# A change to a kernel

A Trainium2 kernel in raw Bass. Each change is traced through the code before it is run; then its result is given, and at the end why.

## The inputs

From the reference program:

~~~python
D_MODEL = 1024
BATCH = 1
SEQ = 256
DEPTH = 2
GRID_W = 64
CTX_LEN = 256
N_MIXERS = 2
HEAD_DIM = 64
DA_HEADS = D_MODEL // (2 * HEAD_DIM)
NA_HEADS = D_MODEL // HEAD_DIM
NA_WIN_ROWS = 8
NA_WIN_COLS = 16
D_FF = ((8 * D_MODEL + 3 * 256 - 1) // (3 * 256)) * 256
ROPE_THETA = 10000.0
Q_BLOCK = 128
EPS = 1e-6
DEPTH_2 = 1
D_CONV = D_MODEL
CONV_WIDTH = 3
MLA_HEADS = 8
QK_NOPE = 128
QK_ROPE = 64
V_HEAD = 128
Q_LORA = 256
KV_LORA = 128
MEM_LEN = 256
MEM_HEADS = 4
MEM_HEAD_DIM = D_MODEL // MEM_HEADS
N_EXPERTS = 16
EXPERT_FF = 1024
CAPACITY_FACTOR = 2
IN_COLS = 3 * D_CONV + Q_LORA + KV_LORA + QK_ROPE + 2 * D_MODEL
_drawn_inputs = setup_inputs
def setup_inputs(seed=0):
    out = dict(first_inputs(seed))
    for name, value in second_inputs(seed + 1).items():
        if name != "x":
            out[name + "_2"] = value
    return out
def setup_inputs(seed=0):
    import zlib
    import numpy as np
    out = dict(_drawn_inputs(seed))
    spreads = {}
    factors = {'norm_mix': 2.88,
     'da_lambda_q1': 4.303,
     'da_lambda_k1': 8.0,
     'da_subln': 3.575,
     'na_rpb': 8.0,
     'norm_mix_g_2': 2.962,
     'conv_b_2': 5.307,
     'q_norm_g_2': 8.0,
     'kv_norm_g_2': 8.0,
     'b_gate_2': 5.979,
     'norm_mem_g_2': 8.0,
     'norm_memkv_g_2': 8.0,
     'norm_moe_g_2': 3.894,
     'norm_final_g_2': 2.828}
    for name, (base, spread) in spreads.items():
        noise = np.random.default_rng([zlib.crc32(name.encode()), seed]).standard_normal(out[name].shape)
        drawn = base * np.exp(spread * noise) if base else spread * noise
        out[name] = __import__('jax').numpy.asarray(drawn.astype(out[name].dtype))
    for name, factor in factors.items():
        out[name] = (out[name] * factor).astype(out[name].dtype)
    return out
~~~

## The kernel

This version passes the check below. Parts that the changes do not touch are left out, as marked.

~~~python
from contextlib import ExitStack
import itertools
import numpy as np
import concourse.bass as bass
from concourse import mybir
F32 = mybir.dt.float32
I32 = mybir.dt.int32
U32 = mybir.dt.uint32
ALU = mybir.AluOpType
ACT = mybir.ActivationFunctionType
AX = mybir.AxisListType
P = 128
D = 1024
KC = D // P
CTX = 256
LAT = 256
TOK = CTX + LAT
# ... lines 18 to 21 left out
HD = 64
# ... lines 23 to 25 left out
LAM_INIT = 0.8 - 0.6 * float(np.exp(-0.3 * 0))
MLA_H = 8
MEM_H = 4
# ... lines 29 to 43 stand in the diff
         ("moe", 8), ("qn", 2), ("kvn", 1), ("subln", 1), ("conv_w", 24), ("conv_b", 8),
         ("b_gate", 16), ("ada_b", 96)]
COL, _n = {}, 0
# ... lines 47 to 50 left out
_CONST = [("ident", 128), ("ones", 128), ("rot_a", 128), ("rot_b", 128), ("cos", LAT), ("sin", LAT),
          ("mask", GRID_W), ("inv", 3 * 32), ("token", 2), ("halves", 2), ("groups", NE)]
# ... lines 53 to 63 left out
        self.share, self.halves, self.plain = share, halves, plain
# ... lines 65 to 81 left out
def plan():
# ... lines 83 to 107 left out
    unit = chunk = a = d = k = pairs = 0
    for s in stages:
        s.u0, s.c0, s.a0, s.d0, s.k0 = unit, chunk, a, d, k
# ... lines 111 to 113 left out
        for _ in range(s.skip):
# ... lines 115 to 128 left out
        self.eng, self.sem, self.n = eng, sem, 0
# ... lines 130 to 133 left out
def diffusion_moe_kernel(nc, t, out):
    st = plan()
    ctx = ExitStack()
    with ctx:
        def sb(name, shape, dt=F32):
            return ctx.enter_context(nc.sbuf_tensor(name, shape, dt))
        def sem(name):
            return ctx.enter_context(nc.semaphore(name))
        ring_all = sb("ring", [P, SLOTS * WIDE + UNIT])
        ring = ring_all[:, 0:SLOTS * WIDE].rearrange("p (s n) -> p s n", s=SLOTS)
        tail = ring_all[:, SLOTS * WIDE:SLOTS * WIDE + UNIT]
        halves = sb("hT", [P, 2, KC, LAT])
        hT = halves[:, :, :, :].rearrange("p a k t -> p k a t")
        h2 = halves[:, 1]
        xn = sb("xn", [P, KC, TOK])
        big = sb("big", [P, 12288])
        aux = sb("aux", [P, 12288])
        work = sb("work", [P, 5120])
# ... lines 152 to 166 left out
        ps = ctx.enter_context(nc.psum_tensor("ps", [P, 8, 512], F32))
# ... lines 168 to 183 left out
        def mod_sums(group, part):
            at = aux[:, 6144:8192] if part else big[:, 7168:9216] if group == 3 else\
# ... lines 186 to 253 left out
        E = work[:, 0:3072].rearrange("p (b c n) -> p b c n", b=3, c=2)
        PT = work[:, 3072:5120].rearrange("p (b n) -> p b n", b=4)
        def pair_block(pair, p, g):
            if pair == 0:
                return PT[:, 2 * p + g, :].rearrange("p (e n) -> p e n", e=2)
            return xn[:, 4 * p + 2 * g:4 * p + 2 * g + 2, lat]
        def both_tiles(pair, g, e, k):
            if pair == 0:
                return work[:, 3072:5120].rearrange("p (t x n) -> p t x n", t=2, x=8)[:, :, 4 * g + 2 * e + k, :]
            return xn.rearrange("p (t x) n -> p t x n", t=2)[:, :, 2 * g + e, CTX + k * P:CTX + (k + 1) * P]
        anm = small[:, 100:104]
        head_diag = [work[:, 2048 + 512 * j:2560 + 512 * j].rearrange("p (a b) -> p a b", b=P) for j in range(2)]
# ... lines 266 to 274 stand in the diff
            over = [i for i in range(SLOTS) if (memo0 + i) % SLOTS * WIDE < (j + 1) * DOUBLE
# ... lines 276 to 293 stand in the diff
        affT = work[0:NE, 4640:4896]
        top = work[0:NE, 4896:4928]
        topi = work[0:NE, 4928:4960].bitcast(U32)
        topf = work[0:NE, 4960:4992]
        turned_top = work[0:NE, 4992:5120].rearrange("p (a h n) -> p a h n", a=2, h=2)
        spread = work[0:NE, 3072:3584]
        own = work[0:NE, 4096:4608]
        grow = aux[:, 7168:8192]
        otok = aux[:, 0:2048].rearrange("p (q d) -> p q d", q=2)
        xe = aux[:, 11264:11776].rearrange("p (k n) -> p k n", k=KC)
        token_row = aux[:, 11776:12032]
        pair_sel = aux[:, 12032:12160].rearrange("p (s n) -> p s n", s=2)
        choice = aux[:, 12160:12184].rearrange("p (g c) -> p g c", c=3)
        pair_choice = aux[:, 12184:12187]
        gx = work[:, 2048:2560].rearrange("p (h t) -> p h t", h=2)
        sg, hp = work[:, 2560:3072], work[:, 3072:3584]
# ... lines 310 to 316 stand in the diff
        s_tab = sem("second_tables_loaded")
        s_bias = sem("rpb_loaded")
        s_copies = sem("rpb_copied")
        s_biasm = sem("bias_masked")
# ... lines 321 to 326 stand in the diff
        s_chunk = sem("chunk_computed")
        s_freeA = sem("chunk_read_by_scalar")
# ... lines 329 to 331 left out
        s_part = sem("group_sums")
# ... lines 333 to 356 left out
        s_osb = sem("heads_out_in_sbuf")
# ... lines 358 to 389 left out
        s_moe = sem("moe_pe")
        s_seed = sem("tokens_in_output_sums")
        s_moeD = sem("moe_vector")
        s_moeA = sem("moe_scalar")
        s_sg = sem("expert_silu")
        s_he = sem("expert_hidden")
        s_xe = sem("expert_tokens")
# ... lines 397 to 404 left out
        s_ye = sem("expert_out_in_sbuf")
        s_scat = sem("expert_out_scattered")
# ... lines 407 to 412 stand in the diff
        s_outr = sem("output_rstd")
        s_wout = sem("weighted_output_rows")
        s_out = sem("output_stored")
        c_dve = sem("vector_steps")
        norms = [
            ("nmem", memT, memG, KC, LAT, "memkv", 0, None),
            ("n0", hT, xn[:, :, :], KC, TOK, "mix0", 0, 0),
            ("suba", xn[:, 0:4, :], xn[:, 0:4, :], 4, TOK, "subln", 2, None),
            ("subb", xn[:, 4:8, :], xn[:, 4:8, :], 4, TOK, "subln", 2, None),
            ("n1c", halves[:, 0], xn[:, :, 0:CTX], KC, CTX, "ffn0", 0, 1),
            ("n1l", h2, xn[:, :, lat], KC, LAT, "ffn0", 0, 1),
            ("n2c", halves[:, 0], xn[:, :, 0:CTX], KC, CTX, "mix1", 0, 2),
# ... lines 425 to 432 left out
        NORM, nd, na, nsq = {}, 0, 0, [0, 0]
# ... lines 434 to 440 left out
        MODS = [(0, 0), (0, 3), (1, 0), (1, 3)]
# ... lines 442 to 486 left out
        JOBS, jobs, job_groups, job_outs = {}, [], [], []
# ... lines 488 to 508 left out
        def order(s, m):
# ... lines 510 to 521 left out
        def _(sp):
            sp.dma_start(cols[:, :], t["cols"]).then_inc(s_mem, 16)
            sp.dma_start(memT, t["memT"]).then_inc(s_mem, 16)
            def stream(src, u0, off, n, width):
                full = n // SLOTS if n > 3 * SLOTS and u0 >= SLOTS else 0
                def load(i, j):
                    s = (u0 + j) % SLOTS
                    if u0 + j >= SLOTS or not isinstance(i, int):
                        sp.wait_ge(s_used, i * SLOTS + (u0 + j - SLOTS + 1))
                    sp.dma_start(ring[:, s, 0:width], src[i * SLOTS + (off + j)]).then_inc(s_land[s], 16)
                if full:
                    with sp.Fori(0, full) as i:
                        for j in range(SLOTS):
                            load(i, j)
                for j in range(full * SLOTS, n):
# ... lines 537 to 547 stand in the diff
                    sp.dma_start(cst[:, :], t["consts"]).then_inc(s_small, 16)
                    stream(t["memkv"], 1, 1, 4, UNIT)
                    sp.dma_start(halves[:, 0], t["ctxT"]).then_inc(s_x, 16)
                    sp.dma_start(h2, t["xT"]).then_inc(s_x, 16)
                    stream(t["memkv"], 5, 5, 3, UNIT)
# ... lines 553 to 606 stand in the diff
                    sp.dma_start(out[q][:, 512 * h:512 * h + 512],
                                 otok[:, q, 512 * h:512 * h + 512]).then_inc(s_out, 16)
            sp.wait_ge(s_out, 64)
        @block.gpsimd
        def _(pool):
# ... lines 612 to 616 left out
            for n in range(MOD_UNITS):
# ... lines 618 to 620 left out
                if n == MOD_EARLY:
                    pool.wait_ge(s_osb, JOBS["da"][3])
                pool.dma_start(mod_unit(n), t[f"ada{l}"][16 * g + 2 * k + part]).then_inc(s_mland[n % 3], 16)
            pool.wait_ge(s_mred, len(MOD_GROUPS))
            pool.wait_ge(s_used, st["down0h"].u0)
# ... lines 626 to 639 left out
            pool.wait_ge(s_used, st["gu1"].u0)
# ... lines 641 to 643 left out
            pool.wait_ge(s_osb, JOBS["mem"][3])
# ... lines 645 to 648 left out
        def _(pe):
            def landed(u0, i, j, per=SLOTS):
                pe.wait_ge(s_land[(u0 + j) % SLOTS], i * (16 * per // SLOTS) + 16 * ((u0 + j) // SLOTS + 1))
            def slot(u0, j):
# ... lines 653 to 658 left out
            def bank_free(s, i, c, per=0):
# ... lines 660 to 663 left out
                elif s.owner == "AD":
                    base, sm = (s.a0, s_freeA) if c % 2 == 0 else (s.d0, s_freeD)
                    pe.wait_ge(sm, i * (per // 2) + (base + c // 2 - 2 + 1))
# ... lines 667 to 672 left out
            def computed(s, c, mm):
                if s.raises(c)[0] == "used":
                    mm.then_inc(s_used, s.share[1])
                else:
                    mm.then_inc(s_chunk, 1)
            def rows(s, rhs, T, nk=KC, per_chunk=1, ready=None, between=None, straight=False):
# ... lines 679 to 682 left out
                def unit(i, j):
                    c, part = j // per_chunk, j % per_chunk
# ... lines 685 to 687 left out
                    for k in range(kper):
                        kk = part * kper + k
                        if ready and j < per_chunk:
                            pe.wait_ge(ready[0], ready[1] + kk)
                        mm = pe.matmul(ps[:, bank(s, c), 0:T], ring[:, slot(s.u0, j), k * P:(k + 1) * P], rhs(kk),
                                       start=kk == 0, stop=kk == nk - 1)
                    mm.then_inc(s_used, 1)
# ... lines 695 to 704 left out
            def seven(s, ready=None, between=None, lead=True):
                T1, T2, T3, T4 = token_sums[s.name]
                def product(m, dst, weights, tokens, first=True, last=True):
                    for k in range(4):
                        mm = pe.matmul(dst, weights[:, k * P:(k + 1) * P], tokens(k), start=first and k == 0,
                                       stop=last and k == 3)
                    return mm
                def parts(m):
                    b = pair_bank(s, m)
                    gate, up = ring[:, slot(s.u0, 2 * m), 0:UNIT], ring[:, slot(s.u0, 2 * m + 1), 0:UNIT]
                    return gate, up, ps[:, b, 0:LAT], ps[:, b + 1, 0:LAT], ps[:, b + 1, LAT:TOK], ps[:, b + 2, 0:LAT], \
                        ps[:, b + 2, LAT:TOK]
                def first(m):
                    gate, up, p1, p6, p7, p4, p5 = parts(m)
# ... lines 719 to 731 left out
                def second(m):
                    gate, up, p1, p6, p7, p4, p5 = parts(m)
# ... lines 734 to 740 left out
                def others(m):
                    gate, up, p1, p6, p7, p4, p5 = parts(m)
# ... lines 743 to 760 left out
                def last(m):
                    gate, up, p1, p6, p7, p4, p5 = parts(m)
# ... lines 763 to 778 left out
                if s.plain:
                    early, late = slice(0, CTX), lat
# ... lines 781 to 802 left out
            def seven_narrow(s, tokens, ready):
                T1, T2, T3, T4 = token_sums[s.name]
                early, later = slice(0, P), slice(P, LAT)
                tsums = 2 * list(token_sums).index(s.name)
                def product(dst, weights, moving, first=True, last=True):
                    for k in range(4):
                        mm = pe.matmul(dst, weights[:, k * P:(k + 1) * P], moving(k), start=first and k == 0,
                                       stop=last and k == 3, skip_group_check=not (first and last))
                    return mm
                def parts(m):
                    b = pair_bank(s, m)
                    gate, up = ring[:, slot(s.u0, 2 * m), 0:UNIT], ring[:, slot(s.u0, 2 * m + 1), 0:UNIT]
                    return gate, up, ps[:, b, 0:P], ps[:, b + 1, 0:P], ps[:, b + 1, P:LAT], ps[:, b + 2, 0:P], \
                        ps[:, b + 2, P:LAT]
                def first(m):
                    gate, up, p1, p6, p7, p4, p5 = parts(m)
# ... lines 819 to 829 left out
                def second(m):
                    gate, up, p1, p6, p7, p4, p5 = parts(m)
# ... lines 832 to 838 left out
                def others(m):
                    gate, up, p1, p6, p7, p4, p5 = parts(m)
# ... lines 841 to 854 left out
                def last(m):
                    gate, up, p1, p6, p7, p4, p5 = parts(m)
# ... lines 857 to 870 left out
            def seven_down(s, between):
                def tokens_of(half, sl):
                    return lambda k: hid[:, 11 * half + k, sl]
                early, late = slice(0, CTX), lat
                def product(dst, weights, tokens, first=True, last=True):
                    for k in range(11):
                        mm = pe.matmul(dst, weights(k), tokens(k), start=first and k == 0, stop=last and k == 10,
                                       skip_group_check=not (first and last))
                    return mm
# ... lines 880 to 969 left out
            def norm_sums(name):
                N = NORM[name]
# ... lines 972 to 982 left out
            def norm_stat(name, src=stats):
                N = NORM[name]
# ... lines 985 to 1279 left out
            def turn_rows(g, later):
# ... lines 1281 to 1284 left out
                else:
                    pe.wait_ge(s_freeD, st["mla"].d0 + g + 1)
# ... lines 1287 to 1310 left out
            N = NORM["nmoe"]
# ... lines 1312 to 1320 left out
            mm.then_inc(s_moe, 1)
            def turn_tokens(q):
# ... lines 1323 to 1325 left out
                mm.then_inc(s_moe, 1)
# ... lines 1327 to 1332 left out
            pe.wait_ge(s_moeD, 1)
            for q in range(2):
                mm = pe.transpose(ps[0:NE, 7, q * P:(q + 1) * P], aff[:, q, :], ident)
            mm.then_inc(s_moe, 1)
# ... lines 1337 to 1341 left out
            seed(0, 0).then_inc(s_seed, 1)
# ... lines 1343 to 1345 left out
            pe.wait_ge(s_moeD, 2)
            pe.matmul(ps[:, 5, 0:2 * CAP], ones[0:NE, :], spread[:, 0:2 * CAP], start=True, stop=True).then_inc(s_moe, 1)
# ... lines 1348 to 1354 left out
            gathered(sel[:, :, 0:2 * CAP]).then_inc(s_moe, 1)
            def other_choices():
                pe.wait_ge(s_moeD, 4)
                pe.matmul(ps[:, 5, 2 * CAP:512], ones[0:NE, :], spread[:, 2 * CAP:512], start=True, stop=True)
                which = own.rearrange("p (g e n) -> p e n g", e=2, n=CAP)
                for e in range(2):
                    for a in range(2):
                        mm = pe.matmul(ps[64 * e:64 * e + 64, 7, 8 * a:8 * a + 8],
                                       turned_top[:, a, :, :].rearrange("p h n -> p (h n)"), which[:, e, 0, :], start=True,
                                       stop=True)
                mm.then_inc(s_moe, 1)
            u0 = st["experts"].u0
            def hidden(k, e):
                return hTe[:, k % 4, 64 * e + 32 * (k // 4):64 * e + 32 * (k // 4) + 32]
            def constants():
# ... lines 1370 to 1410 stand in the diff
                mm.then_inc(s_hturn, 1)
                pe.wait_ge(s_hT, i + (pair + 1))
                if not last:
# ... lines 1414 to 1419 stand in the diff
                mm = product(i, base, 2, hidden, ahead=pair == 0)
                if pair == 0:
                    mm.then_inc(s_moe, 1)
                pe.wait_ge(s_ye, i + (pair + 1))
                pe.wait_ge(s_gx, i + (pair + 1))
                for q in range(2):
                    for h in range(2):
                        mm = pe.matmul(ps[:, 2 * q + h, :], gx[:, h, q * P:(q + 1) * P], ye, start=False, stop=False,
# ... lines 1428 to 1442 stand in the diff
                pe.matmul(ps[:, 2 * q + h, :], gx[:, 0, q * P:(q + 1) * P], (ye, ye_last)[h], start=False, stop=False,
                          skip_group_check=True).then_inc(s_lscat, 1)
# ... lines 1445 to 1454 stand in the diff
            mm.then_inc(s_lprod, 1)
            pe.wait_ge(s_ye, NE // 2)
            pe.wait_ge(s_gx, NE // 2 + 1)
            last_scatter(0, 0)
            pe.wait_ge(s_llast, 32)
# ... lines 1460 to 1464 left out
        def chunk_ready(eng, s, i, c, per=0):
            which, n = s.raises(c)
            eng.wait_ge(s_used if which == "used" else s_chunk, i * (per * s.units // s.chunks) + n)
# ... lines 1468 to 1480 left out
        def _(act):
            def squares(name, only=None):
                N = NORM[name]
# ... lines 1484 to 1488 left out
                if N["n"] and only is None:
                    act.wait_ge(s_part, N["n"])
# ... lines 1491 to 1500 left out
            def group_sums(name, dst=stats):
                N = NORM[name]
                act.wait_ge(s_part, N["n"] + 1)
# ... lines 1504 to 1511 left out
            def shift(name, ks=range(KC)):
                N = NORM[name]
                l, part = MODS[N["m"]]
                for k in ks:
                    act.wait_ge(s_nD, N["n0"] + k + 1)
                    if N["T"] == TOK:
                        act.activation(xn[:, k, 0:CTX], xn[:, k, 0:CTX], ACT.Identity,
                                       bias=mod[:, l, 8 * part + k, 0:1])
                        act.activation(xn[:, k, lat], xn[:, k, lat], ACT.Identity,
                                       bias=mod[:, l, 8 * part + k, 1:2]).then_inc(s_nA, 1)
                    else:
                        dst, c = N["dst"][:, k, :], N["cond"]
                        act.activation(dst, dst, ACT.Identity, bias=mod[:, l, 8 * part + k, c:c + 1]).then_inc(s_nA, 1)
# ... lines 1525 to 1533 left out
            def first_half(s, m, scale=1.0):
                act.wait_ge(s_p1, order(s, m) + 1)
                act.activation(second_sum[:, m % 2, :], ps[:, pair_bank(s, m), 0:LAT], ACT.Copy,
                               scale=scale).then_inc(s_p1sb, 1)
            def pair_copies(s, c0, beside=None, lead=True):
                for m in range(-2 if lead else 0, s.chunks // 2):
# ... lines 1540 to 1544 left out
                    if m >= 0:
                        act.wait_ge(s_p2, order(s, m) + 1)
# ... lines 1547 to 1567 left out
            def silu_moved(s, m):
# ... lines 1569 to 1571 left out
                gate = moved[m % 2]
# ... lines 1573 to 1608 left out
            def turned(j):
# ... lines 1610 to 1615 left out
                        act.activation(pair_block(J["pair"], J["tile"], g),
                                       ps[:, G % 2, :].rearrange("p (e n) -> p e n", e=2), ACT.Copy).then_inc(s_ptsb, 1)
# ... lines 1618 to 1621 left out
            def attention(name):
                a, b, _, _ = JOBS[name]
# ... lines 1624 to 1691 left out
            act.wait_ge(s_part, NORM["n2c"]["n"])
            for k in range(6):
                if k == 2:
                    act.wait_ge(*later_done(st["down0"], 0))
                    first_half(st["down0"], 2)
                    act.wait_ge(s_pq, 2 * order(st["down0"], 2) + 1)
# ... lines 1698 to 1729 left out
            def gates(G):
                act.wait_ge(s_freeD, group_end(G))
                for q in range(2):
                    cut = gate_rows[:, q, 512 * G:512 * G + 512]
                    act.activation(cut, cut, ACT.Sigmoid).then_inc(s_gate, 1)
# ... lines 1735 to 1759 left out
            squares("nmoe")
            group_sums("nmoe")
            act.wait_ge(s_rmax, 1)
            for q in range(2):
                ins = act.activation(aff[:, q, :], ps[:, 7, NE * q:NE * (q + 1)], ACT.Exp, scale=rs[:, q:q + 1],
                                     bias=small[:, 120 + q:121 + q], accum_out=small[:, 122 + q:123 + q])
            ins.then_inc(s_rexp, 1)
# ... lines 1767 to 1774 stand in the diff
            ins.then_inc(s_moeA, 1)
            act.wait_ge(s_moe, 6)
# ... lines 1777 to 1783 stand in the diff
                if last:
                    return
# ... lines 1786 to 1797 stand in the diff
                               accum_out=small[:, 112 + 2 * h + q:113 + 2 * h + q]).then_inc(s_ssq, 1)
            act.wait_ge(s_lprod, 1)
            act.activation(ye, ps[:, 7, :], ACT.Copy).then_inc(s_ye, 1)
# ... lines 1801 to 1812 left out
        def _(dve):
# ... lines 1814 to 1823 left out
            def weighted(name, k):
                N = NORM[name]
# ... lines 1826 to 1836 left out
            def rstd(name, n, r=rs):
                dve.wait_ge(s_stat, NORM[name]["n"] + 1)
# ... lines 1839 to 1866 left out
            def scale(name, bc, ks=None):
                N = NORM[name]
# ... lines 1869 to 1895 left out
            def mod_products(a, b):
                for n in range(a, b):
                    half, k = n // 8, n % 8
# ... lines 1899 to 1921 left out
            def gains(m, g):
                l, part = MODS[m]
# ... lines 1924 to 1960 left out
            def sum_weights(s, m, beside=None):
# ... lines 1962 to 1966 left out
                gate, up = units
# ... lines 1968 to 1975 left out
            def pair_halves(s, m, scale=None):
                b, half = pair_bank(s, m), second_sum[:, m % 2, :]
# ... lines 1978 to 1989 left out
            def pair_sums(s, c0, n, mods):
                for m in range(s.chunks // 2):
                    scale = pair_scale(s, m)
                    plus, p, half = pair_halves(s, m, scale if scale < 1 else None)
                    up = qk[:, c0 + 2 * m + 1, :].rearrange("p (a t) -> p a t", a=2)
# ... lines 1995 to 2002 left out
            def pair_products(s, beside):
# ... lines 2004 to 2006 left out
                for m in range(1, FC):
                    mods = 0 if m in (4, 13) else 1
                    plus, p, half = pair_halves(s, m)
                    up = hid[:, m, :].rearrange("p (a t) -> p a t", a=2)
# ... lines 2011 to 2023 left out
            def down_products(s):
# ... lines 2025 to 2046 left out
                def gated(c, later, src):
# ... lines 2048 to 2058 left out
                for m in range(3):
                    b, half = pair_bank(s, m), second_sum[:, m % 2, :]
# ... lines 2061 to 2116 left out
                    def product():
                        dve.wait_ge(s_gsilu, FC + m)
                        dve.wait_ge(s_up, order(s, m) + 1)
                        dve.tensor_tensor(at, at, silu_out[:, m % 2, 0:LAT], ALU.mult).then_inc(s_freeD, 1)
# ... lines 2121 to 2267 left out
            l, part = MODS[3]
# ... lines 2269 to 2304 left out
            def tile_sums_of(name):
                X, T = group_tokens[name], tile_sums[name]
# ... lines 2307 to 2332 left out
            def group_rows(G, following=False):
                name, g = groups[G]
                b, half = 3 * (G % 2), second_sum[:, G % 2, :]
                first, second = slice(512 * g, 512 * g + 256), slice(512 * g + 256, 512 * g + 512)
                def place(q, at, src):
# ... lines 2338 to 2342 left out
                    gate = gate_rows[:, q, D + at.start:D + at.stop]
# ... lines 2344 to 2412 left out
            tile_sums_of("mla")
# ... lines 2414 to 2439 left out
            dve.wait_ge(s_moe, 1)
# ... lines 2441 to 2446 left out
            dve.tensor_tensor(aff, aff, small[:, 126:128].unsqueeze(2).to_broadcast([P, 2, NE]),
                              ALU.mult).then_inc(s_moeD, 1)
            dve.wait_ge(s_moe, 3)
# ... lines 2450 to 2457 left out
            blocks = own.rearrange("p (e n) -> p e n", e=NE)
# ... lines 2459 to 2466 left out
            spread_out(0, 2).then_inc(s_moeD, 1)
            for a, v in enumerate((topf, top)):
                ins = dve.tensor_copy(turned_top[:, a, :, :], v.unsqueeze(1).to_broadcast([NE, 2, CAP]))
            ins.then_inc(s_moeD, 1)
            dve.wait_ge(s_moe, 5)
            choose(slice(0, 2 * CAP)).then_inc(s_sel, 1)
            spread_out(2, NE).then_inc(s_moeD, 1)
            dve.wait_ge(s_moe, 7)
            choose(slice(2 * CAP, 512)).then_inc(s_moeD, 1)
            dve.tensor_copy(choice[:, :, 0], ps[:, 7, 0:8])
            for h in range(2):
                ins = dve.tensor_scalar(choice[:, :, 1 + h], ps[:, 7, 8:16], const("halves")[:, h:h + 1], None,
                                        ALU.mult)
            link(ins)
            dve.wait_ge(s_moeD, 5)
# ... lines 2482 to 2491 stand in the diff
                dve.tensor_copy(pair_choice.unsqueeze(1), choice[:, bass.ds(i + pair, 1), :]).then_inc(s_pair, 1)
                dve.wait_ge(s_pair, i + (pair + 1))
                for h in range(2):
                    ins = dve.tensor_scalar(gx[:, h, :], token_row, pair_choice[:, 0:1], pair_choice[:, 1 + h:2 + h],
                                            ALU.is_equal, ALU.mult)
                ins.then_inc(s_gx, 1)
                if not last:
                    dve.wait_ge(s_gath, i + (pair + 1))
                    dve.tensor_copy(xe, ps[:, 6, :].rearrange("p (k n) -> p k n", k=KC)).then_inc(s_xe, 1)
# ... lines 2501 to 2508 stand in the diff
            def weighted_out(h, q):
                dve.wait_ge(s_ssq, 2 * h + q + 1)
                cut = slice(512 * h, 512 * h + 512)
                dve.tensor_tensor(otok[:, q, cut], ps[:, 2 * q + h, :], grow[:, cut], ALU.mult).then_inc(s_wout, 1)
# ... lines 2513 to 2524 left out
def _rope_tables(seq, first):
    f = np.float32
    if first:
        half = HD // 2
# ... lines 2529 to 2627 left out
~~~

## The check

Each version is built for the chip and then run in the instruction-level simulator with its race detector on. The run must end, and the outputs must be finite and agree with the reference within bounds. A version can fail by a data race, a semaphore race, a deadlock, NaN or inf, wrong values, a read of memory that it has not written, or a refusal by the build. The simulator fills memory that was never written with NaN and refuses most reads of bytes that still belong to an earlier tile.

## Change 1, to the kernel above

~~~diff
--- before.py
+++ after.py
@@ -29,15 +29,16 @@
 NE = 16
 CAP = 2 * LAT // NE
 SLOTS = 8
-EXPERT_SLOTS = 12
-AHEAD = 2
+EXPERT_SLOTS = 6
+AHEAD = 1
 BEHIND = 4
 UNIT = KC * P
 MOD_GROUPS = [(0, 0), (0, 1), (0, 2), (1, 0), (1, 1), (1, 2)]
 MOD_UNITS = 16 * len(MOD_GROUPS)
 MOD_FIRST, MOD_EARLY = 16, 48
-EARLY = KC
+EARLY = 4
 DOUBLE = 2 * UNIT
+FOURFOLD = 4 * UNIT
 WIDE = FC // 2 * P
 PLAIN = 6
 _COLS = [("mix0", 8), ("mix1", 8), ("ffn0", 8), ("ffn1", 8), ("final", 8), ("mix2", 8), ("mem", 8), ("memkv", 8),
@@ -266,9 +267,7 @@
         head_half = {"suba": 0, "subb": 1}
         asum, arec = small[:, 104:108], small[:, 108:112]
         first_sums = small[:, 128:160]
-        early = [big[:, j * DOUBLE:(j + 1) * DOUBLE] for j in range(6)]
-        early += [aux[:, 7168 + j * DOUBLE:7168 + (j + 1) * DOUBLE] for j in range(EARLY - len(early))]
-        expert_ring = [ring_all[:, j * DOUBLE:(j + 1) * DOUBLE] for j in range(6)]
+        early = [big[:, j * FOURFOLD:(j + 1) * FOURFOLD] for j in range(3)] + [aux[:, 7168:7168 + FOURFOLD]]
         memo0 = st["memo"].u0
         ring_needs = []
         for j in range(6):
@@ -276,18 +275,15 @@
                     and (memo0 + i) % SLOTS * WIDE + UNIT > j * DOUBLE]
             ring_needs.append((memo0 + max(over) + 1, j))
         ring_needs.sort()
-        expert_ring = [expert_ring[j] for _, j in ring_needs]
-        xn_flat = xn[:, :, :].rearrange("p k t -> p (k t)")
-        expert_ring = [halves[:, 0].rearrange("p k t -> p (k t)"), aux[:, 3072:5120]] + expert_ring\
-            + [work[:, 0:DOUBLE], xn_flat[:, 0:DOUBLE], xn_flat[:, DOUBLE:2 * DOUBLE],
-               halves[:, 1].rearrange("p k t -> p (k t)")]
+        expert_ring = [aux[:, 3072:7168]] + [ring_all[:, j * FOURFOLD:(j + 1) * FOURFOLD] for j in range(3)]\
+            + [xn[:, :, :].rearrange("p k t -> p (k t)"), halves[:, :, :, :].rearrange("p a k t -> p (a k t)")]
         assert len(expert_ring) == EXPERT_SLOTS
-        experts = {n: t[n].rearrange("(u a) p d -> u (a p d)", a=2).rearrange("u (p x) -> u p x", p=P)
+        experts = {n: t[n].rearrange("(u a) p d -> u (a p d)", a=4).rearrange("u (p x) -> u p x", p=P)
                    for n in ("gate", "up", "down")}
         turned_banks = ((4, 5), (0, 6))
         hs = aux[:, 0:2048].rearrange("p (s d) -> p s d", s=2)
         sel = aux[:, 2048:3072].rearrange("p (s n) -> p s n", s=2)
-        first_gate = aux[:, 5120:7168]
+        first_gate = work[:, 0:DOUBLE]
         second_gate = [second_sum[:, :, :].rearrange("p b n -> p (b n)"), cst[:, 512:1024], factors[:, :],
                        columns[:, :]]
         aff = work[:, 4608:4640].rearrange("p (s e) -> p s e", s=2)
@@ -310,7 +306,7 @@
         hTe = work[:, 3584:4096].rearrange("p (c n) -> p c n", c=4)
         ye = work[:, 4096:4608]
         ye_last = sg
-        unread = aux[:, 5120:7168]
+        unread = work[:, 0:DOUBLE]
         s_small = sem("small_inputs_loaded")
         s_x = sem("tokens_loaded")
         s_early = sem("early_units_landed")
@@ -321,6 +317,7 @@
         s_mem = sem("mem_loaded")
         s_land = [sem(f"unit_landed_{i}") for i in range(SLOTS)]
         s_eland = [sem(f"expert_unit_landed_{i}") for i in range(EXPERT_SLOTS)]
+        s_efirst = [sem(f"first_expert_unit_landed_{i}") for i in range(EXPERT_SLOTS)]
         s_gate0 = sem("first_gate_unit_landed")
         s_gate1 = sem("second_gate_unit_landed")
         s_used = sem("unit_used")
@@ -407,6 +404,8 @@
         s_ssq = sem("output_squares")
         s_res = sem("later_output_rows")
         s_resA = sem("first_output_rows")
+        s_second = sem("second_rows_of_last_units_landed")
+        s_third = sem("third_rows_of_last_units_landed")
         s_llast = sem("second_halves_of_last_units_landed")
         s_lprod = sem("halves_of_last_product")
         s_lscat = sem("blocks_of_last_pair_scattered")
@@ -537,11 +536,11 @@
                     load(0, j)
             def early_units(a, b):
                 for j in range(a, b):
-                    sp.dma_start(early[j], experts["down"][4 * (j % 2) + j // 2]).then_inc(s_early, 16)
+                    sp.dma_start(early[j], experts["down"][2 * (j % 2) + j // 2]).then_inc(s_early, 16)
             for s in st.values():
                 if s.name == "memo":
                     sp.wait_ge(s_used, st["mix"].u0 + 8)
-                    early_units(0, 6)
+                    early_units(0, 3)
                 if s.name == "memk":
                     stream(t["memkv"], 0, 0, 1, UNIT)
                     sp.dma_start(cond[:, :, :], t["cond"]).then_inc(s_small, 16)
@@ -553,54 +552,72 @@
                 elif s.units:
                     stream(t[s.weights[0]], s.u0, s.weights[1], s.units, s.width)
             sp.wait_ge(s_osb, JOBS["mem"][3])
-            early_units(6, EARLY)
-            sp.dma_start(first_gate, experts["gate"][0]).then_inc(s_gate0, 16)
+            early_units(3, EARLY)
             def second_gate_block(b):
-                sp.dma_start(second_gate[b], experts["gate"][4][:, 512 * b:512 * b + 512]).then_inc(s_gate1, 16)
+                a = DOUBLE + 512 * b
+                sp.dma_start(second_gate[b], experts["gate"][0][:, a:a + 512]).then_inc(s_gate1, 16)
             for b in range(3):
                 second_gate_block(b)
             u0 = st["experts"].u0
+            def half_of_first(n, h):
+                part, j = divmod(n + AHEAD, 4)
+                j = (0, 2, 3, 1)[j] if part == 0 else j
+                cut = slice(DOUBLE * h, DOUBLE * h + DOUBLE)
+                sp.dma_start(expert_ring[n][:, cut], experts[("gate", "up")[part]][2 * (j % 2) + j // 2][:, cut])\
+                  .then_inc(s_efirst[n], 16)
+            half_of_first(0, 0)
+            half_of_first(0, 1)
+            half_of_first(5, 0)
+            for need, j in ring_needs:
+                sp.wait_ge(s_used, need)
+                half_of_first(1 + j // 2, j % 2)
+            sp.wait_ge(s_part, NORM["nmoe"]["n"] + 1)
+            sp.dma_start(first_gate, experts["gate"][0][:, 0:DOUBLE]).then_inc(s_gate0, 16)
+            sp.wait_ge(s_moe, 1)
+            second_gate_block(3)
+            sp.wait_ge(s_moe, 4)
+            half_of_first(4, 0)
+            half_of_first(4, 1)
+            sp.wait_ge(s_seed, 1)
+            half_of_first(5, 1)
             def last_units(i, base, pair):
+                rows = "p (a d) -> p a d"
+                for h in range(2):
+                    cut = slice(DOUBLE * h, DOUBLE * h + DOUBLE)
+                    for e in range(2):
+                        n = base + 8 + e
+                        if h == 0:
+                            sp.wait_ge(s_used, i * 12 + (u0 + n - EXPERT_SLOTS + 1))
+                        sp.dma_start(expert_ring[n % EXPERT_SLOTS][:, cut],
+                                     experts["down"][i * 4 + 4 * pair + 2 * e][:, cut])\
+                          .then_inc(s_second if h else s_eland[n % EXPERT_SLOTS], 16)
+                for e in range(2):
+                    n = base + 10 + e
+                    sp.wait_ge(s_used, i * 12 + (u0 + n - EXPERT_SLOTS + 1))
+                    sp.dma_start(expert_ring[n % EXPERT_SLOTS][:, 0:DOUBLE],
+                                 experts["down"][i * 4 + 4 * pair + 2 * e + 1][:, 0:DOUBLE]).then_inc(s_third, 16)
                 for h in range(2):
                     for e in range(2):
-                        n = base + 22 + e
-                        if h == 0:
-                            sp.wait_ge(s_used, i * 24 + (u0 + n - EXPERT_SLOTS + 1))
+                        n = base + 10 + e
                         half = slice(512 * h, 512 * h + 512)
-                        sp.dma_start(expert_ring[n % EXPERT_SLOTS].rearrange("p (a d) -> p a d", a=2)[:, :, half],
-                                     experts["down"][i * 8 + 8 * pair + 4 * e + 3]
-                                     .rearrange("p (a d) -> p a d", a=2)[:, :, half])                          .then_inc(s_llast if h else s_eland[n % EXPERT_SLOTS], 16)
+                        sp.dma_start(expert_ring[n % EXPERT_SLOTS].rearrange(rows, a=4)[:, 2:4, half],
+                                     experts["down"][i * 4 + 4 * pair + 2 * e + 1].rearrange(rows, a=4)[:, 2:4, half])\
+                          .then_inc(s_llast if h else s_eland[n % EXPERT_SLOTS], 16)
             def pair_units(i, base, pair, parts, last=False):
                 for part, name in enumerate(parts):
-                    for j in range(8):
-                        n = 8 * part + j
-                        if base + n < 0 or last and n >= 22:
+                    for j in range(4):
+                        n = 4 * part + j
+                        if base + n < EXPERT_SLOTS and base < 0 or last and n >= 8:
                             continue
                         slot = (base + n) % EXPERT_SLOTS
-                        at = base + n if base < 0 else EXPERT_SLOTS
-                        if base + n >= EXPERT_SLOTS:
-                            sp.wait_ge(s_used, i * 24 + (u0 + base + n - EXPERT_SLOTS + 1))
-                        elif at == 0:
-                            sp.wait_ge(s_used, st["mla"].u0 + 8)
-                        elif at == 1:
-                            sp.wait_ge(s_osb, JOBS["mla"][3])
-                        elif 2 <= at < 8:
-                            sp.wait_ge(s_used, ring_needs[at - 2][0])
-                        elif at == 8:
-                            sp.wait_ge(s_part, NORM["nmoe"]["n"] + 1)
-                        elif at == 9:
-                            sp.wait_ge(s_moe, 1)
-                            second_gate_block(3)
-                            sp.wait_ge(s_moe, 4)
-                        elif at == EXPERT_SLOTS - 1:
-                            sp.wait_ge(s_seed, 1)
-                        sp.dma_start(expert_ring[slot], experts[name][i * 8 + (8 * pair + 4 * (j % 2) + j // 2)])\
+                        sp.wait_ge(s_used, i * 12 + (u0 + base + n - EXPERT_SLOTS + 1))
+                        sp.dma_start(expert_ring[slot], experts[name][i * 4 + (4 * pair + 2 * (j % 2) + j // 2)])\
                           .then_inc(s_eland[slot], 16)
             pair_units(0, -AHEAD, 0, ("gate", "up"))
             with sp.Fori(0, NE // 2 - 2) as i:
-                pair_units(i, 16 - AHEAD, 1, ("gate", "up", "down"))
-            pair_units(NE // 2 - 2, 16 - AHEAD, 1, ("gate", "up", "down"), last=True)
-            last_units(NE // 2 - 2, 16 - AHEAD, 1)
+                pair_units(i, 8 - AHEAD, 1, ("gate", "up", "down"))
+            pair_units(NE // 2 - 2, 8 - AHEAD, 1, ("gate", "up", "down"), last=True)
+            last_units(NE // 2 - 2, 8 - AHEAD, 1)
             for h in range(2):
                 for q in range(2):
                     sp.wait_ge((s_resA, s_res)[q], h + 1)
@@ -1370,41 +1387,48 @@
                 for _ in range(2):
                     pe.matmul(ps[:, 6, :], ident, cst[:, 0:512], start=True, stop=True)
             def blocks(unit):
-                return [unit[:, 512 * b:512 * b + 512] for b in range(4)]
-            def product(i, base, part, lhs, ahead=False):
-                for kk in range(4):
+                return [unit[:, 512 * b:512 * b + 512] for b in range(unit.shape[-1] // 512)]
+            PER_PART, PER_PAIR, FIRST_GATE = 4, 12, (1, 0)
+            def product(i, base, part, lhs, ahead=False, order=None):
+                first, order = order == FIRST_GATE, order or (0, 1)
+                for kk in order:
                     srcs = []
                     for e in range(2):
-                        n = base + 8 * part + 2 * kk + e
+                        n = 3 * e - 1 if first and kk == 0 else e if first else base + 4 * part + 2 * kk + e
                         if ahead:
                             srcs.append(blocks(early[2 * kk + e]))
-                        elif n == -AHEAD:
+                        elif n < 0:
                             pe.wait_ge(s_gate0, 16)
-                            srcs.append(blocks(first_gate))
-                        elif n < 0:
                             pe.wait_ge(s_gate1, 64)
-                            srcs.append(second_gate)
+                            srcs.append(blocks(first_gate) + second_gate)
+                        elif n < EXPERT_SLOTS and base < 0:
+                            pe.wait_ge(s_efirst[n], 32)
+                            srcs.append(blocks(expert_ring[n]))
                         else:
-                            pe.wait_ge(s_eland[n % EXPERT_SLOTS], i * (24 // EXPERT_SLOTS * 16)
-                                       + 16 * (n // EXPERT_SLOTS + 1))
+                            pe.wait_ge(s_eland[n % EXPERT_SLOTS], i * (12 // EXPERT_SLOTS * 16)
+                                       + 16 * (n // EXPERT_SLOTS))
                             srcs.append(blocks(expert_ring[n % EXPERT_SLOTS]))
-                    for a in range(2):
-                        k = 2 * kk + a
+                    for a in range(4):
+                        k = 4 * kk + a
                         for e in range(2):
                             for h in range(2):
                                 o = 64 * e + 32 * h
                                 mm = pe.matmul(ps[o:o + 32, (4, 5, 7)[part], :], lhs(k, e),
-                                               srcs[e][2 * a + h], start=k == 0, stop=k == KC - 1)
-                            if a and not ahead and base + 8 * part + 2 * kk + e >= 0:
+                                               srcs[e][2 * a + h], start=kk == order[0] and a == 0,
+                                               stop=kk == order[-1] and a == 3)
+                            if a == 3 and not ahead and not (first and kk == e == 0):
                                 mm.then_inc(s_used, 1)
                 return mm
-            def pair_steps(i, pair, base, last=False):
-                pe.wait_ge(s_xe, i + (pair + 1))
-                for part in range(2):
-                    if part and pair == 0:
-                        other_choices()
-                        pe.wait_ge(s_moeD, 5)
-                    product(i, base, part, lambda k, e: xe[:, k, e * CAP:(e + 1) * CAP])
+            def gathered_tokens(k, e):
+                return xe[:, k, e * CAP:(e + 1) * CAP]
+            def pair_steps(i, pair, base, last=False, gated=False):
+                if not gated:
+                    pe.wait_ge(s_xe, i + (pair + 1))
+                    product(i, base, 0, gathered_tokens, order=FIRST_GATE if pair == 0 else None)
+                if pair == 0:
+                    other_choices()
+                    pe.wait_ge(s_moeD, 5)
+                product(i, base, 1, gathered_tokens)
                 pe.wait_ge(s_he, i + (pair + 1))
                 for c in range(4):
                     mm = pe.transpose(ps[:, 6, c * P:(c + 1) * P], hp[:, c * P:(c + 1) * P], ident)
@@ -1414,6 +1438,8 @@
                     pe.wait_ge(s_psel, i + (pair + 1))
                     gathered(pair_sel).then_inc(s_gath, 1)
                 if pair == 0:
+                    pe.wait_ge(s_xe, 2)
+                    product(0, base + PER_PAIR - PER_PART, 0, gathered_tokens)
                     pe.wait_ge(s_early, 16 * EARLY)
                 if last:
                     return
@@ -1428,15 +1454,16 @@
                                        skip_group_check=True)
                 mm.then_inc(s_scat, 1)
             pair_steps(0, 0, -AHEAD)
-            with pe.Fori(0, NE // 2 - 2) as i:
-                pair_steps(i, 1, 16 - AHEAD)
-            pair_steps(NE // 2 - 2, 1, 16 - AHEAD, last=True)
+            pair_steps(0, 1, 8 - AHEAD, gated=True)
+            with pe.Fori(0, NE // 2 - 3) as i:
+                pair_steps(i, 2, 20 - AHEAD)
+            pair_steps(NE // 2 - 2, 1, 8 - AHEAD, last=True)
             def last_product(kk, h):
                 for a in range(2):
                     for e in range(2):
-                        o, n = 64 * e + 32 * a, 32 - AHEAD + 2 * kk + e
+                        o, n, r = 64 * e + 32 * a, 16 - AHEAD + kk // 2 * 2 + e, kk % 2 * 2 + a
                         mm = pe.matmul(ps[o:o + 32, (7, 5)[h], :], hidden(2 * kk + a, e),
-                                       expert_ring[n % EXPERT_SLOTS][:, a * UNIT + h * 512:a * UNIT + (h + 1) * 512],
+                                       expert_ring[n % EXPERT_SLOTS][:, r * UNIT + h * 512:r * UNIT + (h + 1) * 512],
                                        start=kk == 0, stop=kk == 3)
                 return mm
             def last_scatter(h, q):
@@ -1445,10 +1472,12 @@
             for kk in range(4):
                 if kk in (1, 2):
                     constants()
-                for e in range(2):
-                    n = 32 - AHEAD + 2 * kk + e
-                    pe.wait_ge(s_eland[n % EXPERT_SLOTS], (NE // 2 - 2) * (24 // EXPERT_SLOTS * 16)
-                               + 16 * (n // EXPERT_SLOTS + 1))
+                if kk in (1, 2):
+                    pe.wait_ge((s_second, s_third)[kk - 1], 32)
+                for e in range(2 if kk in (0, 3) else 0):
+                    n = 16 - AHEAD + kk // 2 * 2 + e
+                    pe.wait_ge(s_eland[n % EXPERT_SLOTS], (NE // 2 - 2) * (12 // EXPERT_SLOTS * 16)
+                               + 16 * (n // EXPERT_SLOTS))
                 mm = last_product(kk, 0)
                 if kk < 3:
                     last_product(kk, 1)
@@ -1767,8 +1796,8 @@
             for q in (1, 0):
                 act.wait_ge(s_moe, 2 if q else 4)
                 for j, b in enumerate(turned_banks[q]):
-                    ins = act.activation(hs[:, q, 512 * j:512 * j + 512].rearrange("p (k a n) -> p k n a", k=2, a=2),
-                                         ps[:, b, :].rearrange("p (k n a) -> p k n a", k=2, a=2),
+                    ins = act.activation(hs[:, q, 512 * j:512 * j + 512].rearrange("p (a n) -> p n a", a=4),
+                                         ps[:, b, :].rearrange("p (n a) -> p n a", a=4),
                                          ACT.Copy, scale=rs[:, q:q + 1])
                     if q and j == 0:
                         ins.then_inc(s_moeA, 1)
@@ -1777,7 +1806,7 @@
             act.activation(xe, ps[:, 6, :].rearrange("p (k n) -> p k n", k=KC), ACT.Copy).then_inc(s_xe, 1)
             u0 = st["experts"].u0
             def pair_steps(i, pair, base, last=False):
-                act.wait_ge(s_used, i * 24 + (base + 8))
+                act.wait_ge(s_used, i * 12 + (base + 4))
                 act.activation(sg, ps[:, 4, :], ACT.Silu).then_inc(s_sg, 1)
                 act.wait_ge(s_hturn, i + (pair + 1))
                 act.activation(hTe, ps[:, 6, :].rearrange("p (c n) -> p c n", c=4), ACT.Copy).then_inc(s_hT, 1)
@@ -1786,12 +1815,12 @@
                 if isinstance(i, int):
                     act.wait_ge(s_moe, 8)
                 else:
-                    act.wait_ge(s_used, i * 24 + (base + 24))
+                    act.wait_ge(s_used, i * 12 + (base + 12))
                 act.activation(ye, ps[:, 7, :], ACT.Copy).then_inc(s_ye, 1)
             pair_steps(0, 0, u0 - AHEAD)
             with act.Fori(0, NE // 2 - 2) as i:
-                pair_steps(i, 1, u0 + 16 - AHEAD)
-            pair_steps(NE // 2 - 2, 1, u0 + 16 - AHEAD, last=True)
+                pair_steps(i, 1, u0 + 8 - AHEAD)
+            pair_steps(NE // 2 - 2, 1, u0 + 8 - AHEAD, last=True)
             def last_squares(h, q):
                 act.wait_ge(s_lscat, 2 * h + q + 1)
                 act.activation(unread[:, 512 * (2 * h + q):512 * (2 * h + q) + 512], ps[:, 2 * q + h, :], ACT.Square,
@@ -2482,10 +2511,10 @@
             u0 = st["experts"].u0
             def pair_steps(i, pair, base, last=False):
                 dve.wait_ge(s_sg, i + (pair + 1))
-                dve.wait_ge(s_used, i * 24 + (base + 16))
-                turned = "p (m n a) -> p m n a"
-                dve.tensor_tensor(hp.rearrange("p (m a n) -> p m n a", m=2, a=2), sg.rearrange(turned, m=2, a=2),
-                                  ps[:, 5, :].rearrange(turned, m=2, a=2), ALU.mult).then_inc(s_he, 1)
+                dve.wait_ge(s_used, i * 12 + (base + 8))
+                turned = "p (n a) -> p n a"
+                dve.tensor_tensor(hp.rearrange("p (a n) -> p n a", a=4), sg.rearrange(turned, a=4),
+                                  ps[:, 5, :].rearrange(turned, a=4), ALU.mult).then_inc(s_he, 1)
                 if not last:
                     dve.tensor_copy(pair_sel, sel[:, :, bass.ds(i * (2 * CAP) + (pair + 1) * 2 * CAP, 2 * CAP)])\
                        .then_inc(s_psel, 1)
@@ -2501,8 +2530,8 @@
                     dve.wait_ge(s_scat, i + (pair + 1))
             pair_steps(0, 0, u0 - AHEAD)
             with dve.Fori(0, NE // 2 - 2) as i:
-                pair_steps(i, 1, u0 + 16 - AHEAD)
-            pair_steps(NE // 2 - 2, 1, u0 + 16 - AHEAD, last=True)
+                pair_steps(i, 1, u0 + 8 - AHEAD)
+            pair_steps(NE // 2 - 2, 1, u0 + 8 - AHEAD, last=True)
             dve.wait_ge(s_gx, NE // 2)
             dve.tensor_tensor(gx[:, 0, :], gx[:, 0, :], gx[:, 1, :], ALU.add).then_inc(s_gx, 1)
             dve.wait_ge(s_grow, 16)
~~~

### Trace

1. Hunks in order.
- Constants: EXPERT_SLOTS 6, AHEAD 1, EARLY 4, new FOURFOLD 4096.
- `early`: three 4096-wide units in `big`, one in `aux[7168:11264]`.
- `expert_ring`: `aux[3072:7168]`, three of `ring_all`, all of `xn`, all of `halves`.
- `experts` regrouped a=4. `first_gate` and `unread` move to `work[0:2048]`.
- New semaphores `s_efirst`, `s_second`, `s_third`.
- SP: early loads, half loads, `pair_units`, `last_units`.
- PE: `product`, `pair_steps` with pair 1's gate hoisted, the last products.
- ScalarE and VectorE: a=4 permutations and new `s_used` counts.

2. Sizes. `big` holds 3 x 4096 = 12288. `ring_all` is 8 x 1408 + 1024 = 12288, also 3 x 4096. `xn` is 8 x 512 and `halves` 2 x 8 x 256, both 4096. The list has 1+3+1+1 = 6 slots, which meets the assert. No allocation grows.

3. Does the weight layout match the operands? With a=4, partition p of a unit holds rows 4p..4p+3 of a 512-row block, so row = 512kk + 4p + a. `hs` is written as `(a n)` from `(n a)` per 512-column bank, so chunk k = 4j + a holds columns 512j + 4n + a. `product` uses `k = 4 * kk + a`. `hp` gets the same turn, and `hidden(k, e)` picks chunk k%4 and half k//4. Rows agree for gate, up and down. The unit number 4p + 2e + kk agrees with `2 * (j % 2) + j // 2`.

4. First gate. base = -1, order (1, 0). For kk=1, n = e: 0, 1. For kk=0, n = 3e-1: -1, 2. The loader maps n=0 to j=2 (e0, kk1), n=1 to j=3 (e1, kk1), n=2 to j=1 (e1, kk0), while -1 is `experts["gate"][0]`, e0 kk0. All four match. `blocks(first_gate) + second_gate` gives eight blocks, the second four from column 2048 on. `start=kk == order[0] and a == 0` falls on kk=1 for each 32-partition quadrant, so no quadrant's accumulation is restarted by kk=0.

5. `s_used` in pair 0: n=0, 1, 2 increment and -1 does not, giving u0+3. ScalarE waits `base + 4` = u0-1+4 = u0+3. Up uses n=3..6, reaching u0+7; VectorE waits u0-1+8. Down is `ahead` and adds none. The hoisted product uses base 7, n=7..10, reaching u0+11, which is ScalarE's first loop wait. Up n=11..14 gives u0+15 and down n=15..18 gives u0+19, both as waited. The PE loop's base 19 with 12 per trip continues this; a middle trip i=2 is pair 4, n offset 43..54, in the same numbering.

6. Landing counts. First loads go to `s_efirst`, two halves each, and PE waits the full 32. The Trainium skill's DMA page says only the full count shows that data landed, and the wait is for the full sum of both. Afterwards `16 * (n // 6)`: n=6 in slot 0 waits 16, its first `s_eland` load; n=19 in slot 1 (loads 7, 13, 19) waits 48. Each trip adds 32. Reload n=6 waits `s_used` u0+1, raised by n=0; n=12 waits u0+7, raised by n=6. No two ordinary loads of one slot are in flight together.

7. Were the removed guards needed? `s_used, st["mla"].u0 + 8` protected `halves[:, 0]`, and `s_osb, JOBS["mla"][3]` protected `aux[3072:5120]`. The new loads follow only `s_osb, JOBS["mem"][3]` and the streams. The stage table is left out, but `ring_needs` treats memo's eight units as the last contents of the ring. Loading memo's final unit waits `u0 + j - SLOTS + 1` = memo0, so every earlier unit, mla's included, has been consumed; mla's projection consumes the attention's output. That reading makes both guards implied. It rests on mla preceding memo, which the ring code suggests but no printed table shows.

8. Remaining half loads. `aux[5120:7168]` was already written after the mem wait. Ring halves land at 2048j after their own need: slot 1 + j//2, half j%2. `work[0:2048]` keeps its nmoe `s_part` wait, `columns` its `s_moe` 1, `xn` its `s_moe` 4, `halves[:, 1]` its `s_seed`. Those are all raised before the first expert product needs anything behind them in SP's queue, so no cycle arises.

9. Does the hoisted gate deadlock or race? PE waits `s_xe` 2. VectorE copies xe after `s_gath` 1, and PE issues `gathered(pair_sel)` just before. `pair_choice` needs `choice`, fed by `other_choices`, issued earlier; the `s_scat` wait comes after the xe copy. Bank 4 was read by Silu, then `s_sg`, VectorE's product, `s_he`, and PE's wait on `s_he` 1: ordered. Overwriting `xe` follows part 1 through `s_gath`. ScalarE's next `sg` write waits u0+11, behind the same `s_he`. Bank 6's next transpose comes after `s_xe` 2, hence after that copy. The second call has `gated=True`, so the gate is not repeated.

10. Pair 1: up writes bank 5 after VectorE's `s_he` 1; down writes bank 7 after `s_ye` 1. `s_he`, `s_hT`, `s_ye` and `s_gx` all wait for 2. The loop's first trip waits `s_xe` 3. Five trips cover pairs 2..6, and the last call has i+pair = 7. `s_xe` totals one from ScalarE plus seven, so its wait of 8 is met.

11. Tail, i=6, base 7. Units n=15, 16 (slots 3, 4) wait for n=9, 10; n=17, 18 (slots 5, 0) wait for n=11, 12: 72+u0+12 and +13, correct. First rows of 15, 16 raise `s_eland`; rows 2, 3 raise `s_second` to 32; rows 0, 1 of 17, 18 raise `s_third` to 32; rows 2, 3 by column half raise `s_eland`, then `s_llast`. PE: kk=0 waits 192+32 = 224 on slot 3, whose loads 9, 15, ..., 87 number 14, or 224. kk=1 and 2 wait 32 on the new semaphores. kk=3 waits 224 on slot 5 and 240 on slot 0, 15 loads. `r = kk % 2 * 2 + a` selects exactly the landed rows, and the printed `s_llast` wait stands before the remaining half.

12. `unread` in `work[0:2048]` is written after `s_lscat`, long after PE read `first_gate`. `early[3]` covers the old units 6 and 7 exactly, so `grow`'s overlap is unchanged; its load is left out.

13. The counters, layouts and buffer handovers agree throughout. The riskiest access is the early half load into `aux[3072:7168]` and `halves[:, 0]` without the mla waits; the stream's `sp.wait_ge(s_used, i * SLOTS + (u0 + j - SLOTS + 1))` closes it, given the stage order. The forecast is a pass, with a data race the likeliest alternative.

Verdict before the run: it passes the check (chance of passing: 83 in 100).

### Result

The version passed the check. It also gave the right result on a Trainium2 chip.

## Why change 1 passed

A near version failed with a data race:

~~~text
RaceCondition: Single-core race (core 0)
WRITE(ring) without proper synchronization with prior op READ(ring) which is PE instruction #4097, but this WRITE is only synchronized with PE instructions through #4094. The current op is SDMA packets on HWDGE queue of SP (qSPDynamicHW) engines 0,1,2,3,4,5,6,7,8,9,10,11,12,13,14,15 (#318 on engine 0).
Prior Instruction I-6493 :  PE Matmult out=[dt.float32@ps_set+264192:[[4096, 32], [1, 512]]] in=[dt.float32@ring_set:[[12288, 128], [1, 512]], dt.float32@aux_set+11296:[[12288, 128], [1, 32]]] start_tensor_calc=False stop_tensor_calc=False tile_size=(128, 32) tile_position=(0, 64) 
[cut]
~~~

From that version to this one:

~~~diff
--- before.py
+++ after.py
@@ -1395,5 +1395,5 @@
                     srcs = []
                     for e in range(2):
-                        n = 2 * e - 1 if first and kk == 0 else e if first else base + 4 * part + 2 * kk + e
+                        n = 3 * e - 1 if first and kk == 0 else e if first else base + 4 * part + 2 * kk + e
                         if ahead:
                             srcs.append(blocks(early[2 * kk + e]))
~~~

The most fragile point is the first pair's gate, where the unit number, the landing wait and the slot's reuse all follow one formula. `order=FIRST_GATE` runs `kk` 1 before 0, so units are read as n = 0, 1, then -1, 2. `n = 3 * e - 1` gives -1 and 2. These match the loader's `j = (0, 2, 3, 1)[j]`, and each of n = 0, 1, 2 raises `s_used` in turn.

The near version's `2 * e - 1` gave -1 and 1, so `kk` 0 read unit 1 a second time. The message fits that exactly. `aux_set+11296` is `xe` (11264) at k=0, e=1; `tile_position=(0, 64)` is e=1, h=0; ring offset 0 is `expert_ring[1]`. The write is likely the load of n=7 into slot 1, whose `sp.wait_ge(s_used, ...)` asks u0+2. Unit 1's first read meets it with its last matmul, likely #4094. The next three are e=0 h=0, e=0 h=1 and then e=1 h=0, #4097: the read left unordered.

The deciding rule comes from the code: a slot is reloaded once its unit number is counted, so no unit may be read after its count. The message shows the breach. The near version also multiplied the wrong weights, #4097 among those products; the run ended before the outputs were compared.

The trace in hindsight. Step 4 decided it: it worked out -1 and 2 for `kk` 0 and matched all four units with the loader. Steps 5 and 6 tied the same numbers to `s_used` and to slot reuse, though the reload of n=7 was not worked out. Recounted: 72+u0+12 and +13 for n = 17 and 18, waits of 224, 224 and 240 in the tail, and `s_xe` 8 all hold. Step 7 rested on the unprinted stage order for the dropped mla guards, and step 13 ranked that access riskiest, while the near run failed elsewhere. The simulator pass settles that doubt for the checker's race detection; the chip run gave a right result but shows no ordering by itself.

To carry over. Where a change reorders units in a ring whose reloads wait on a running count, list the unit number of every read on the special first trip, and check that each loaded unit is read once, in the order in which its count is raised.
